# A change to a kernel

A Trainium2 kernel in raw Bass. Each change is traced through the code before it is run; then its result is given, and at the end why.

## The inputs

From the reference program:

~~~python
D_MODEL = 1024
BATCH = 1
SEQ = 512
DEPTH = 2
N_MIXERS = 2
N_A = (DEPTH + 1) // 2
N_B = DEPTH // 2
EPS = 1e-6
M_HEADS = 8
M_DV = D_MODEL // M_HEADS
M_DK = M_DV // 2
M_CHUNK = 128
GATE_CAP = 15.0
A_IN = 2 * M_HEADS * M_DK + 2 * D_MODEL + 2 * M_HEADS
G_CHUNK = 128
G_FFN = 4 * D_MODEL
G_HALF = G_FFN // 2
G_GROUP = 128
G_GROUPS = G_HALF // G_GROUP
FFN_HIDDEN = 4 * D_MODEL
DEPTH_2 = 1
Q_BLOCK = 128
H_A = 8
QK_NOPE = 128
QK_ROPE = 64
V_DIM = 128
Q_LORA = 256
KV_LORA = 128
ROPE_THETA = 10000.0
H_B = 16
KV_B = 4
GROUP = H_B // KV_B
HD_B = 64
WINDOW = 128
NUM_BUCKETS = 32
MAX_DISTANCE = 128
D_FF = 2816
CONV_W = 3
W_IN_SIZES = (Q_LORA, KV_LORA + QK_ROPE, H_B * HD_B, KV_B * HD_B, KV_B * HD_B, D_MODEL, D_MODEL)
W_IN_COLS = sum(W_IN_SIZES)
W_IN_SPLITS = tuple(int(s) for s in np.cumsum(W_IN_SIZES)[:-1])
_drawn_inputs = setup_inputs
def setup_inputs(seed=0):
    out = dict(first_inputs(seed))
    for name, value in second_inputs(seed + 1).items():
        if name != "x":
            out[name + "_2"] = value
    return out
def setup_inputs(seed=0):
    import zlib
    import numpy as np
    out = dict(_drawn_inputs(seed))
    spreads = {}
    factors = {'b_b_in': 7.853,
     'b_ln_g': 3.307,
     'b_ln_b': 8.0,
     'norm1_g_2': 5.248,
     'q_a_norm_g_2': 8.0,
     'kv_a_norm_g_2': 8.0,
     'sinks_2': 8.0,
     'conv_b_2': 19.99,
     'norm2_g_2': 7.882}
    for name, (base, spread) in spreads.items():
        noise = np.random.default_rng([zlib.crc32(name.encode()), seed]).standard_normal(out[name].shape)
        drawn = base * np.exp(spread * noise) if base else spread * noise
        out[name] = __import__('jax').numpy.asarray(drawn.astype(out[name].dtype))
    for name, factor in factors.items():
        out[name] = (out[name] * factor).astype(out[name].dtype)
    return out
~~~

## The kernel

This version passes the check below. Parts that the changes do not touch are left out, as marked.

~~~python
import math
from contextlib import ExitStack
import numpy as np
import concourse.bass as bass
from concourse import mybir
F32 = mybir.dt.float32
F32R = mybir.dt.float32r
I32 = mybir.dt.int32
ALU = mybir.AluOpType
ACT = mybir.ActivationFunctionType
AX = mybir.AxisListType.X
P = 128
S = 512
D = 1024
KB = D // P
NC = S // P
# ... lines 17 to 66 left out
def program(nc, A, out):
    ctx = ExitStack()
    with ctx:
# ... lines 70 to 75 left out
        for name, kb in (("X", 16), ("H", 32), ("G", 32), ("U", 32), ("Y", 16), ("RAW", 16), ("WHI", 16),
                         ("WLO", 16), ("AD", 8), ("T", 8), ("S2", 4), ("C", 4)):
# ... lines 78 to 89 left out
        def sem(name):
            if name not in sems:
                sems[name] = ctx.enter_context(nc.semaphore(name))
            return sems[name]
# ... lines 94 to 103 left out
        T = [at(f"tmp{i}", "T", [P, S], F32, i * 2048) for i in range(4)]
        sqa = at("sq_sum", "S2", [P, S])
        diag = at("diag", "S2", [P, S], F32, 2048)
        rs_sb = at("rs_sb", "C", [P, S])
# ... lines 108 to 111 left out
        bandm = at("t5_row_sb", "C", [WH, 512], F32, 2048)
# ... lines 113 to 115 left out
        ones = sm("ones", [P, P])
# ... lines 117 to 126 left out
        bank = [ctx.enter_context(nc.psum_tensor(f"bank{i}", [P, S], F32)) for i in range(8)]
# ... lines 128 to 139 left out
        qT = at("q_T", "G", [P, 4, S])
        kT = at("k_T", "G", [P, 4, S], F32, 8192)
        v_tok = at("v_tok", "G", [P, NC, D], F32, 16384)
# ... lines 143 to 166 left out
        s_old = mx("s_old", [P, 4, NC])
        n_bd = mx("n_bd", [P, 4, 2])
        den = mx("den", [P, 8])
# ... lines 170 to 175 left out
        C_bd = at("C_bd", "C", [P, 4, 256])
        kw = at("kw", "S2", [P, 4 * P])
# ... lines 178 to 206 left out
        cos = at("cos", "C", [P, S])
        sin = at("sin", "C", [P, S], F32, 2048)
# ... lines 209 to 216 left out
        pt = rt + [at(f"probs_t{i}", "C", [P, S], F32, i * 2048) for i in range(2)]
# ... lines 218 to 350 left out
        def _(pe):
            def evacuated(bk, q):
                pe.wait_ge(sem(f"evac{bk}"), q + 1)
            def tile(t, s, q, hi, lo, kc=KB, tok=False, ready=None):
# ... lines 355 to 357 left out
                for b in range(2):
                    evacuated(2 * s + b, q)
                    for half in range(2 if tok else 1):
                        for k in range(kc):
# ... lines 362 to 369 left out
                            else:
                                bs = slice(b * P, b * P + P)
# ... lines 372 to 376 left out
            def ada_mm(a, s):
                pe.wait_ge(sem("ada_summed"), a + 1)
                for j in range(2):
                    mm = pe.matmul(bank[4 + s][:, j:j + 1], acc[:, s, j * P:j * P + P],
                                   ones[:, 0:1], start=True, stop=True)
                mm.then_inc(sem("ada_mm"), 1)
            def stats(name, blocks, skip=lambda b: False):
                for b, sq in enumerate(blocks):
# ... lines 385 to 387 left out
                    for c in range(NC):
                        mm = pe.matmul(stat[:, c:c + 1], sq[:, c * P:c * P + P], ones[:, 0:1],
# ... lines 390 to 392 left out
            def spread(name, out=None, dg=None):
                pe.wait_ge(sem("diag_ready"), NI[name] + 1)
                pe.matmul(RS[:] if out is None else out, ones[:], (diag if dg is None else dg)[:],
                          start=True, stop=True).then_inc(sem("rs_ready"), 1)
            def sums(half, n, sq, first=True, last=True):
                pe.wait_ge(sem(f"sq_ready{half}"), n + 1)
                for c in range(2):
                    mm = pe.matmul(bank[4 * half][:, c:c + 1], sq[:, half * HALF + c * P:half * HALF + c * P + P],
                                   ones[:, 0:1], start=(first and c == 0), stop=(last and c == 1), skip_group_check=True)
# ... lines 402 to 405 left out
            def spread_half(half, n):
                pe.wait_ge(sem(f"diag_ready{half}"), n + 1)
                pe.matmul(bank[4 * half][:, 0:HALF], ones[:], diag[:, half * HALF:half * HALF + HALF],
                          start=True, stop=True).then_inc(sem(f"rs_ready{half}"), 1)
            def pair(t, q, hi, lo, ready=None, between=None):
                for half in range(2):
                    hs = slice(half * HALF, half * HALF + HALF)
                    for m in range(4):
# ... lines 414 to 418 left out
                        bs = slice(b * P, b * P + P)
# ... lines 420 to 422 left out
                            ab = [(wh[:, k, bs], hi[:, k, hs]), (wh[:, k, bs], lo[:, k, hs]), (wl[:, k, bs], hi[:, k, hs])]
                            for j, (x, y) in enumerate(ab):
                                mm = pe.matmul(bank[4 * half + m][:, hs], x, y, start=(k == 0 and j == 0),
                                               stop=(k == KB - 1 and j == 2))
                        mm.then_inc(sem("block_done" if half else "half_done"), 1)
                        if between:
                            between(half, m)
            def boundary(name, t, q, hi, lo, before_second=None):
                kb_ = BOUNDS[name]
                def between(half, m):
                    if half == 0 and m == 3 and before_second:
                        before_second()
                    if half and m == 0:
                        sums(0, 9 * kb_, sqa)
                    if half and m == 1:
                        spread_half(0, 2 * kb_)
                pair(t, q, hi, lo, between=between)
                if name != "out2":
                    x_sums(name, 0)
                sums(1, 9 * kb_, sqa)
                if name != "out2":
                    spread_half(0, 2 * kb_ + 1)
                spread_half(1, 2 * kb_)
            def second_norm(name):
                def between(half, m):
                    if half == 0 and m:
                        x_sums(name, 1, [range(2), range(2, 6), range(6, KB)][m - 1])
                    if half == 0 and m == 3:
                        spread_half(1, 2 * BOUNDS[name] + 1)
                return between
            def h_halves(name):
                return [(sem(f"h_ready{half}"), 8 * BOUNDS[name]) for half in range(2)]
            def mixer():
                bcast = lambda x: x.broadcast_to([8, P])
                pe.wait_ge(sem("gw_split"), 1)
                for c in range(NC):
                    for k in range(KB):
                        h_c, l_c = h_hi[:, k, c * P:c * P + P], h_lo[:, k, c * P:c * P + P]
                        for j, (x, y) in enumerate([(h_c, gw_hi[:, k]), (h_c, gw_lo[:, k]), (l_c, gw_hi[:, k])]):
                            mm = pe.matmul(bank[4][:, c * 16:c * 16 + 16], x, y, start=(k == j == 0),
                                           stop=(k == KB - 1 and j == 2))
                mm.then_inc(sem("gates_mm"), 1)
                for b in range(4):
                    evacuated(b, N0["a_out"] // 4)
                for c in range(NC):
                    for pair in range(4):
                        mm = pe.transpose(bank[c][:, pair * P:pair * P + P], kT[:, pair, c * P:c * P + P], ident)
                    mm.then_inc(sem("k_turned"), 1)
                pe.wait_ge(sem("gates_ready"), 1)
                for c in range(NC):
                    pe.transpose(bank[5][0:8, c * P:c * P + P], in_g[:, c], ident)
                    mm = pe.transpose(bank[6][0:8, c * P:c * P + P], log_f[:, c], ident)
                mm.then_inc(sem("gates_turned"), 1)
                pe.wait_ge(sem("nm_ready"), 1)
                for h in range(8):
                    if h < 4:
                        pe.wait_ge(sem("k_tok"), h + 1)
                    else:
                        pe.wait_ge(sem("nm_copied"), h - 3)
                    pe.matmul(bank[h % 4][:], bcast(ident[0:8, h:h + 1]), nm8[:], start=True, stop=True)\
                        .then_inc(sem("nm_mm"), 1)
                pe.wait_ge(sem("gate_funcs"), 3)
                for a, src in enumerate([s8, lf8, em8]):
                    for c in range(NC):
                        o = 64 + (a * NC + c) * 8
                        pe.transpose(bank[7][:, o:o + 8], src[:, c * P:c * P + P], ident[0:8, 0:8])
                for h in range(8):
                    r = 64 * (h % 2)
                    mm = pe.matmul(bank[7][r:r + 64, 160 + 4 * (h // 2):164 + 4 * (h // 2)],
# ... lines 492 to 501 stand in the diff
                            r = slice(64 * (h % 2), 64 * (h % 2) + 64)
# ... lines 503 to 516 stand in the diff
                            h = 2 * j + hg
                            pe.matmul(bank[4 + hg][:, j * P:j * P + P], T[hg][:, j * P:j * P + P],
                                      v_tok[:, c, h * P:h * P + P], start=True, stop=True)
# ... lines 520 to 534 stand in the diff
                            pe.wait_ge(sem("m_gated"), 2 * c + hg)
# ... lines 536 to 541 stand in the diff
            for i, rows in enumerate(ROWS):
                n = sum(k for _, k in rows)
                mm = pe.transpose(bank[4][:, c0:c0 + n], rows_sb[i][0:n, :], ident[0:n, 0:n])
                c0 += n
            mm.then_inc(sem("cols_ready"), 1)
            pe.wait_ge(sem("ones_set"), 1)
            pe.wait_ge(sem("x_in"), 16 * NC)
            for b in range(KB):
                if b >= 4:
                    pe.wait_ge(sem("x_copied"), b - 3)
                for c in range(NC):
                    mm = pe.transpose(bank[b % 4][:, c * P:c * P + P], x_tok[:, c, b * P:b * P + P], ident)
                mm.then_inc(sem("x_turned"), 1)
                if b:
                    stats("x0", [T[k % 2] for k in range(KB)], lambda k, b=b: k != b - 1)
            stats("x0", [T[k % 2] for k in range(KB)], lambda k: k != KB - 1)
            for a in range(ADA_HEAD):
                ada_mm(a, a % 2)
            spread("x0")
            def a_in(i0, tok):
                def body(i):
                    for s in range(2):
                        tile(2 * (i + i0) + s, s, i + i0, h_hi, h_lo, tok=tok,
                             ready=[(sem("h_ready"), 0)] if s == 0 and i0 == 0 else None)
                        ada_mm(ADA_HEAD + 2 * (i + i0) + s, s)
                loop(pe, 2, body)
            a_in(0, False)
            a_in(2, True)
            a_in(4, False)
            mixer()
            t0, q0 = T0["a_out"], N0["a_out"] // 4
            pe.wait_ge(sem("mix_out"), 2 * NC)
            for i in range(2):
                tile(t0 + i, i % 2, q0 + i // 2, h_hi, h_lo, ready=None)
                ada_mm(20 + i, i % 2)
            pe.wait_ge(sem("t5_in"), 48)
            pe.matmul(bank[6][0:WH, :], relb[:], onehot[:], start=True, stop=True).then_inc(sem("t5_mm"), 1)
            def last_ada():
                for i in range(2, 4):
                    ada_mm(20 + i, i % 2)
                pe.wait_ge(sem("ada_added"), 1)
            boundary("a_out", t0 + 2, q0 + 1, h_hi, h_lo, before_second=last_ada)
            def ffn(name, first, ada):
                t0, q0 = T0[name], N0[name] // 4
                def group(g, ada=ada, last=False, after=None):
                    if after:
                        pair(t0, q0, h_hi, h_lo, after, second_norm(after))
                    for j in range(2 if after else 0, 6 if last else 8):
                        up = j < 4
                        ready = None
                        if j == 4:
                            ready = [(sem("ffn_g"), G0[name] + 4 + 8 * g)]
                        tile(t0 + 8 * g + j, j % 2, q0 + 4 * g + j // 2, h_hi if up else g_hi, h_lo if up else g_lo,
                             ready=ready)
                        if ada and (not last or j < 2):
                            ada_mm(22 + 8 * g + j, j % 2)
                group(0, after=first)
                with pe.Fori(1, 3) as g:
                    group(g)
                group(3, last=True)
                boundary(name, t0 + 30, q0 + 15, g_hi, g_lo)
            ffn("ffn0", "a_out", True)
            t0, q0 = T0["b_in"], N0["b_in"] // 4
            norm = second_norm("ffn0")
            for half in range(2):
                for s in range(2):
                    m = 2 * s + half
                    if half == 0:
                        pe.wait_ge(sem("split_done"), t0 + s + 1)
                    evacuated(m, q0)
# ... lines 612 to 653 left out
            pair(t0, q0, h_hi, h_lo, "ffn1", second_norm("ffn1"))
# ... lines 655 to 663 left out
            for c in range(NC):
                mm = pe.matmul(bank[4][:, c:c + 1], T[2][:, c * P:c * P + P], ones[:, 0:1], start=(c == 0),
# ... lines 666 to 704 left out
            def la_scores(u):
# ... lines 706 to 708 left out
                r = slice(64 * (h % 2), 64 * (h % 2) + 64)
                cs = slice(c * P, c * P + P)
                pe.matmul(bank[4 + u % 4][:], qn[:, h, cs], kn[:, h, :], start=True, stop=False)
                pe.matmul(bank[4 + u % 4][:], qr[r, h // 2, cs], krope[r, 0, :], start=False, stop=True)\
# ... lines 713 to 739 left out
            def wa_scores(u):
# ... lines 741 to 744 left out
                r = slice(64 * (h % 2), 64 * (h % 2) + 64)
# ... lines 746 to 798 left out
        def _(act):
# ... lines 800 to 816 left out
            def y_square(m, y, hs=slice(0, S)):
# ... lines 818 to 823 left out
            def boundary(name, u, q, y, shift):
                kb_ = BOUNDS[name]
                two = name != "out2"
                hs = [slice(half * HALF, half * HALF + HALF) for half in range(2)]
# ... lines 828 to 862 left out
                    rs_out(1, 2 * kb_)
                    hi(0, range(KB))
                    x_squares(1, range(KB))
                    rs_out(1, 2 * kb_ + 1)
                else:
                    hi(0, range(4))
                    y_square(2, y[2], hs[1])
                    hi(0, range(4, KB))
                    y_square(3, y[3], hs[1])
                    step_end(u, 1, q)
                    rs_out(1, 2 * kb_)
                hi(1, range(KB))
            act.wait_ge(sem("cols_copied"), 1)
            act.activation(c_act[:], col("c", 0, KB), ACT.Silu).then_inc(sem("c_act"), 1)
            for b in range(KB):
                act.wait_ge(sem("x_turned"), b + 1)
                act.activation(X[:, b], bank[b % 4][:], ACT.Copy).then_inc(sem("x_copied"), 1)
                act.wait_ge(sem("x_copied"), b + 1)
                if b >= 2:
                    act.wait_ge(sem("sq_used"), b - 1)
                else:
                    act.wait_ge(sem("cols_ready"), 1)
                act.activation(T[b % 2][:], X[:, b], ACT.Square).then_inc(sem("sq_ready"), 1)
            for s in range(2):
                act.wait_ge(sem(f"tile_in{s}"), 16)
                act.activation(w_hi[s][:], raw[s][:], ACT.Copy).then_inc(sem("hi_done"), 1)
            ada_in(ADA_HEAD, 0, ADA_HEAD)
            h_split(0)
            def a_in(i, kind, i0):
                for s in range(2):
                    q = i + i0
                    for b in range(2):
                        done(s, b, q)
                        src = bank[2 * s + b]
                        m = 2 * s + b
                        if kind == "q":
                            x = act.activation(qT[:, m], src[:], ACT.Copy)
                        elif kind == "k":
                            x = act.activation(kT[:, m], src[:], ACT.Copy, scale=DK ** -0.5)
                        elif kind == "v":
                            x = act.activation(v_tok[:, 2 * b:2 * b + 2, bass.ds((2 * i + s) * 256, 256)],
                                               src[:].rearrange("p (c n) -> p c n", c=2), ACT.Copy)
                        else:
                            x = act.activation(gate_o[:, bass.ds(4 * i + m, 1), :].rearrange("p a n -> p (a n)"),
                                               src[:], ACT.Sigmoid)
                        x.then_inc(sem(f"evac{2 * s + b}"), 1)
                    step_end(q, s, q)
                    ada_in(9 + 2 * q + s, 0, 9 + 2 * q + s)
            a_in(0, "q", 0)
            a_in(0, "k", 1)
            loop(act, 2, lambda i: a_in(i, "v", 2))
            loop(act, 2, lambda i: a_in(i, "o", 4))
            act.wait_ge(sem("gates_in"), 32)
            act.activation(gw_hi[:], gw_raw[:], ACT.Copy).then_inc(sem("gw_hi"), 1)
            for c in range(NC):
                act.wait_ge(sem("k_turned"), c + 1)
                act.activation(k_tok[:, c], bank[c][:], ACT.Copy).then_inc(sem("k_tok"), 1)
            act.wait_ge(sem("gate_args"), 1)
            act.activation(gate_t[:], gate_z[:], ACT.Tanh, scale=1.0 / CAP).then_inc(sem("gate_funcs"), 1)
            act.wait_ge(sem("gate_args"), 2)
            act.activation(neg_abs[:], neg_abs[:], ACT.Exp)
            act.drain()
            act.activation(ln1p[:], neg_abs[:], ACT.Ln, bias=1.0).then_inc(sem("gate_funcs"), 1)
            for h in range(8):
                act.wait_ge(sem("nm_mm"), h + 1)
                act.activation(neg_m[:, h].rearrange("p c t -> p (c t)"), bank[h % 4][:], ACT.Copy)\
                   .then_inc(sem("nm_copied"), 1)
            act.wait_ge(sem("gate_args"), 3)
            act.activation(lf8[:], lf8[:], ACT.Exp)
            act.activation(em8[:], em8[:], ACT.Exp)
# ... lines 933 to 946 stand in the diff
            u0, q0 = T0["a_out"] // 2, N0["a_out"] // 4
            for i in range(2):
                y_squares(i, [Y[:, 2 * i + b] for b in range(2)])
                step_end(u0, i, q0)
                ada_in(21 + i, 0, 21 + i)
            for i in range(2, 4):
                ada_in(21 + i, int(i == 3), 21 + i if i < 3 else 0)
            boundary("a_out", u0 + 1, q0 + 1, [Y[:, b] for b in range(4, KB)], 24)
            act.wait_ge(sem("t5_row"), 1)
            act.dma_start(t5_dram, bandm[:].unsqueeze(1).broadcast_to([WH, P, 512])).then_inc(sem("t5_out"), 16)
            def ffn(name, ada, shift):
                u0, q0 = T0[name] // 2, N0[name] // 4
                def hidden(m, j, ready, hs=slice(0, S), out_of=None, evac=True):
                    act.wait_ge(*ready)
                    t, i = T[m][:, hs], (bank[m] if out_of is None else bank[out_of])
                    r = act.activation(t, i[:, hs], ACT.Relu)
                    if evac:
                        r.then_inc(sem(f"evac{m}"), 1)
                    act.drain()
                    act.activation(t, t, ACT.Square)
                    act.drain()
                    act.activation(g_hi[:, 2 * j + m % 2, hs], t, ACT.Copy).then_inc(sem("ffn_ghi"), 1)
                def group(g, ada=ada, last=False, first=False):
                    if first:
                        for half in range(2):
                            for m in range(4):
                                ready = ((sem("block_done"), 4 * q0 + m + 1) if half
                                         else (sem("half_done"), PAIRS[name + " first"] + m + 1))
                                hidden(m, m // 2, ready, slice(half * HALF, half * HALF + HALF), 4 * half + m, half == 1)
                                if half and m % 2:
                                    step_end(u0, m // 2, q0)
                    for j in range(2 if first else 0, 6 if last else 8):
                        s, q = j % 2, q0 + 4 * g + j // 2
                        if last and j >= 4:
                            y_squares(s, [Y[:, 2 * (j - 4) + b] for b in range(2)])
                        if j < 4:
                            for b in range(2):
                                act.wait_ge(sem("ffn_g"), G0[name] + 8 * g + 2 * j + b + 1)
                                hidden(2 * s + b, j, (sem("block_done"), 4 * q + 2 * s + b + 1))
                        step_end(u0 + 4 * g + j // 2, s, q)
                        if ada and (not last or j < 1):
                            ada_in(23 + 8 * g + j, 1, 8 * g + j - 1)
                group(0, first=True)
                with act.Fori(1, 3) as g:
                    group(g)
                group(3, last=True)
                boundary(name, u0 + 15, q0 + 15, [Y[:, b] for b in range(4, KB)], shift)
            ffn("ffn0", True, 48)
            u0, q0 = T0["b_in"] // 2, N0["b_in"] // 4
            def v_gelu(i, s, b):
                m = 2 * s + b
                act.wait_ge(sem(f"evac{m}"), q0 + i + 2)
                act.activation(v_all[:, 2 * b:2 * b + 2, bass.ds((2 * i + s) * 256, 256)],
                               T[m][:].rearrange("p (c n) -> p c n", c=2), ACT.Gelu).then_inc(sem("v_gelu"), 1)
            for b in range(2):
                for s in range(2):
                    v_gelu(0, s, b)
                    if b:
                        w_split(u0, s, 4 * q0 + s + 3)
            with act.Fori(1, 4) as i:
                for s in range(2):
                    for b in range(2):
                        v_gelu(i, s, b)
                    step_end(u0 + i, s, q0 + i)
            def b_in_u(i):
                for s in range(2):
                    for b in range(2):
                        m = 2 * s + b
                        done(s, b, q0 + 4 + i)
                        act.activation(u_T[:, bass.ds(4 * i + m, 1), :].rearrange("p a n -> p (a n)"), bank[m][:],
# ... lines 1017 to 1033 left out
            for i in range(4):
# ... lines 1035 to 1047 left out
                if i == 0:
                    for half in range(2):
                        hs = slice(half * HALF, half * HALF + HALF)
                        for m in range(4):
# ... lines 1052 to 1055 left out
                            rows = slice(0, 64 if m == 3 else P)
# ... lines 1057 to 1109 left out
            for u in range(units + LA_LAG):
                if u < units:
# ... lines 1112 to 1114 left out
                    act.activation(T[u % 4][:], bank[4 + u % 4][:], ACT.Exp, bias=soft[:, 0, u % 8:u % 8 + 1], scale=scale,
# ... lines 1116 to 1120 left out
            for u in range(4, units + WA_LAG):
# ... lines 1122 to 1124 left out
                if h < WH and c == 0:
                    act.wait_ge(sem("wa_max"), h + 1)
                    i0 = 4 * (h % 2)
                    for k in range(NC):
                        n, i = 256 if k in (0, NC - 1) else SPAN, i0 + k
                        act.activation(wa_p[:, i, 0:n], wa_p[:, i, 0:n], ACT.Exp, bias=soft[:, 0, i:i + 1],
                                       accum_out=soft[:, 1, i:i + 1])
                    act.activation(soft[:, 3, i0:i0 + 4], soft[:, 0, i0:i0 + 4], ACT.Exp, bias=sink[:, h:h + 1])
# ... lines 1133 to 1176 left out
        def _(dve):
# ... lines 1178 to 1219 left out
            def boundary(name, q, y, add, y_gain_, gain, shift):
                kb_ = BOUNDS[name]
                two = name != "out2"
                hs = [slice(half * HALF, half * HALF + HALF) for half in range(2)]
# ... lines 1224 to 1353 left out
            dve.memset(ones[:], 1.0)
# ... lines 1355 to 1370 left out
            def a_in(i, i0=0, gate=False):
                for s in range(2):
                    if i0 == 0 and isinstance(i, int) and i == 0 and s == 0:
                        ada_sum(ADA_HEAD, 0, ada_raw, (sem("ada_in"), 16))
                    else:
                        ada(ADA_HEAD + 2 * (i + i0) + s, s)
                    if gate:
                        for b in range(2):
                            m = 2 * s + b
                            dve.wait_ge(sem(f"evac{m}"), i + i0 + 2)
                            x = gate_o[:, bass.ds(4 * i + m, 1), :].rearrange("p a n -> p (a n)")
                            dve.tensor_scalar(x, x, V[:, bass.ds(COL["a_hnorm_g"] + 4 * i + m, 1)], None, ALU.mult)
                    w_rest(i + i0, s)
            a_in(0)
            loop(dve, 3, lambda i: a_in(i, 1))
            loop(dve, 2, lambda i: a_in(i, 4, True))
            ada_add(19, 1)
            dve.wait_ge(sem("gw_hi"), 1)
            dve.tensor_tensor(gw_lo[:], gw_raw[:], f32(gw_hi[:]), ALU.subtract).then_inc(sem("gw_split"), 1)
            dve.memset(C_bd[:], 0.0)
            dve.memset(n_bd[:], 0.0)
            dve.memset(m_prev[:, 0:1], 0.0)
            dve.wait_ge(sem("gates_mm"), 1)
            dve.tensor_tensor(gate_z[:], bank[4][:, 0:64].rearrange("p (c g) -> p c g", c=NC),
                              b_if[:].unsqueeze(1).broadcast_to([P, NC, 16]), ALU.add).then_inc(sem("gate_args"), 1)
            dve.wait_ge(sem("gate_funcs"), 1)
            dve.tensor_scalar(gate_t[:], gate_t[:], CAP, None, ALU.mult)
            dve.drain()
            f = gate_t[:, :, 8:16]
            dve.tensor_copy(in_g[:], gate_t[:, :, 0:8])
            dve.scalar_tensor_tensor(neg_abs[:], f, -1.0, f, ALU.mult, ALU.min).then_inc(sem("gate_args"), 1)
            dve.wait_ge(sem("gate_funcs"), 2)
            dve.scalar_tensor_tensor(log_f[:], f, 0.0, ln1p[:], ALU.min, ALU.subtract)
            dve.drain().then_inc(sem("gates_ready"), 1)
            dve.wait_ge(sem("gates_turned"), 1)
            dve.tensor_copy(s8[:], bank[5][0:8, :])
            dve.tensor_copy(lf8[:], bank[6][0:8, :])
            dve.drain()
            for c in range(NC):
                cs = slice(c * P, c * P + P)
                dve.tensor_tensor_scan(b8[:, cs], ones[0:8, :], lf8[:, cs], 0.0, ALU.mult, ALU.add)
            dve.drain()
            dve.tensor_tensor(s8[:], s8[:], b8[:], ALU.subtract)
            for c in range(NC):
                cs = slice(c * P, c * P + P)
                e = c * P + P - 1
                dve.drain()
                dve.tensor_tensor_scan(m8[:, cs], ones[0:8, :], s8[:, cs], m_prev[:, c:c + 1], ALU.mult, ALU.max)
                dve.drain()
                dve.tensor_tensor(m_prev[:, c + 1:c + 2], b8[:, e:e + 1], m8[:, e:e + 1], ALU.add)
            dve.drain()
            dve.tensor_scalar(nm8[:], m8[:], -1.0, None, ALU.mult).then_inc(sem("nm_ready"), 1)
            dve.scalar_tensor_tensor(em8[:], b8[:], -1.0, m8[:], ALU.mult, ALU.subtract)
            for c in range(NC):
                cs = slice(c * P, c * P + P)
                dve.tensor_scalar(lf8[:, cs], m8[:, cs], -1.0, m_prev[:, c:c + 1], ALU.mult, ALU.add)
            dve.drain()
            for c in range(NC):
                dve.tensor_copy(s_old8[:, c:c + 1], lf8[:, c * P + P - 1:c * P + P])
            dve.drain().then_inc(sem("gate_args"), 1)
            dve.wait_ge(sem("tok_mm"), 1)
            dve.tensor_copy(tok3[:].rearrange("p a c h -> p (a c h)"), bank[7][:, 64:160])
            dve.tensor_copy(s_old[:].rearrange("p a c -> p (a c)"), bank[7][:, 160:176])
            dve.wait_ge(sem("nm_copied"), 8)
            dve.tensor_copy(neg_m_last[:], neg_m[:, :, :, P - 1])
            dve.drain()
            dve.tensor_tensor(w_k[:], tok3[:, 0], neg_m_last[:].rearrange("p h c -> p c h"), ALU.add)\
               .then_inc(sem("gate_args"), 1)
            nm = neg_m[:].rearrange("p h c t -> p (h c) t")
            dve.tensor_tensor(nm, nm, keep_neg.unsqueeze(1).broadcast_to([P, 32, P]), ALU.add)
# ... lines 1441 to 1481 stand in the diff
                                          tok3[:, 1, c, hg:8:2].unsqueeze(2).broadcast_to([P, 4, P]), ALU.mult)
                    dve.tensor_tensor(den[:], bank[7][:, 200:208], tok3[:, 1, c], ALU.mult)
# ... lines 1484 to 1494 stand in the diff
                dve.tensor_tensor(den2[:], den2[:], tok3[:, 2, c], ALU.max)
                dve.drain()
                dve.reciprocal(rden[:], den2[:])
                for hg in range(2):
                    dve.wait_ge(sem("m_sq"), 2 * c + hg + 1)
                    dve.tensor_reduce(msq[:, hg:8:2], v4(bank[4 + hg]), AX, ALU.add)
                dve.drain()
                dve.tensor_tensor(msv[:], msq[:], rden[:], ALU.mult)
                dve.drain()
# ... lines 1504 to 1509 stand in the diff
                for hg in range(2):
# ... lines 1511 to 1516 stand in the diff
                       .then_inc(sem("m_gated"), 1)
                for hg in range(2):
                    dve.wait_ge(sem("m_hi"), 2 * c + hg + 1)
                    dve.tensor_tensor(h_lo[:, hg:8:2, cs], v4(T[2 + hg]), f32(h_hi[:, hg:8:2, cs]),
                                      ALU.subtract).then_inc(sem("mix_out"), 1)
            u0, q0 = T0["a_out"] // 2, N0["a_out"] // 4
            for i in range(2):
                if i == 0:
                    ada_sum(20, 0, ada_raw, (sem("ada_in"), 16 * 13))
                else:
                    ada(21, 1)
                for b in range(2):
                    y_block(i, b, q0, Y[:, 2 * i + b], False, True, i == b == 0)
                w_rest(u0, i)
            dve.wait_ge(sem("t5_mm"), 1)
            dve.tensor_tensor(bandm[:], bank[6][0:WH, :], bandm[:], ALU.add).then_inc(sem("t5_row"), 1)
            ada(22, 0)
            ada(23, 1)
            ada_add(23, 1)
            dve.drain().then_inc(sem("ada_added"), 1)
            y_gain(0, 0, 1, 16)
            h_gain(1, 0, 2, 32)
            y_gain(1, 0, 3, 40)
            dve.drain()
            boundary("a_out", q0 + 1, [Y[:, b] for b in range(4, KB)], False, ycol[:, 0], hcol[:, 1], 24)
            def ffn(name, with_ada, y_gain_, gain, shift):
                u0, q0 = T0[name] // 2, N0[name] // 4
                dve.memset(Y[:], 0.0)
                dve.drain()
                def rest(m, j, n_hi, hs=slice(0, S)):
                    dve.wait_ge(sem("ffn_ghi"), n_hi)
                    y = 2 * j + m % 2
                    return dve.tensor_tensor(g_lo[:, y, hs], T[m][:, hs], f32(g_hi[:, y, hs]), ALU.subtract)
                def group(g, last=False, first=False):
                    if first:
                        for half in range(2):
                            for m in range(4):
                                r = rest(m, m // 2, GHI0[name] - 4 + 4 * half + m + 1, slice(half * HALF, half * HALF + HALF))
                                if half:
                                    r.then_inc(sem("ffn_g"), 1)
                                if half and m % 2:
                                    w_rest(u0, m // 2)
                    for j in range(2 if first else 0, 6 if last else 8):
                        s, q = j % 2, q0 + 4 * g + j // 2
                        if with_ada and (not last or j < 2):
                            if first and j == 2:
                                ada_sum(24, 0, ada_raw, (sem("ada_in"), 16 * 17))
                            else:
                                ada(22 + 8 * g + j, s)
                        if with_ada and last and j == 2:
                            ada_add(47, 1)
                        for b in range(2):
                            if j < 4:
                                rest(2 * s + b, j, GHI0[name] + 8 * g + 2 * j + b + 1).then_inc(sem("ffn_g"), 1)
                            else:
                                y = 2 * (j - 4) + b
                                y_block(s, b, q, Y[:, y], True, last, y == 0)
                        w_rest(u0 + 4 * g + j // 2, s)
                group(0, first=True)
                with dve.Fori(1, 3) as g:
                    group(g)
                group(3, last=True)
                if with_ada:
                    h_gain(2, 1, 0, 48 + 8)
                    y_gain(2, 1, 1, 48 + 16)
                    h_gain(3, 1, 2, 48 + 32)
                    y_gain(3, 1, 3, 48 + 40)
                    dve.drain()
                boundary(name, q0 + 15, [Y[:, b] for b in range(4, KB)], True, y_gain_, gain, shift)
# ... lines 1586 to 1822 left out
        def _(pool):
# ... lines 1824 to 1826 left out
            def boundary(name, t):
                kb_ = BOUNDS[name]
                hs = slice(HALF, S)
                def half_power(half, n):
                    pool.wait_ge(sem(f"var_ready{half}"), n + 1)
                    c = slice(2 * half, 2 * half + 2)
# ... lines 1833 to 1853 left out
            for c in range(NC):
                pool.wait_ge(sem("m_var"), c + 1)
# ... lines 1856 to 1873 left out
def constants():
    eye = np.eye(P, dtype=np.float32)
    upper = np.triu(np.ones((P, P), np.float32))
# ... lines 1877 to 1906 left out
~~~

## The check

Each version is built for the chip and then run in the instruction-level simulator with its race detector on. The run must end, and the outputs must be finite and agree with the reference within bounds. A version can fail by a data race, a semaphore race, a deadlock, NaN or inf, wrong values, a read of memory that it has not written, or a refusal by the build. The simulator fills memory that was never written with NaN and refuses most reads of bytes that still belong to an earlier tile. The race detector takes semaphore waits and drains, with what follows from them, as order. Queue order serves between TensorE's matmuls and transposes, except in the row-tile case below; on another engine it does not order a compute instruction's write after an earlier compute instruction's read, whatever the distance. It also counts as data races, when nothing orders them, two engines on one PSUM bank and 32-partition quadrant, reads included; two matmuls from different row tiles of one tiling mode into one bank and quadrant; and two Pool instructions in which different Q7 cores both read or both write the same 16 partitions, the cores being counted from each operand's start partition. A wait on an engine's compute instruction covers its earlier compute instructions. Most reads of SBUF or PSUM bytes last written under another tensor's name are refused, padding included.

## Change 1, to the kernel above

~~~diff
--- before.py
+++ after.py
@@ -492,10 +492,10 @@
                                    ident[0:8, h:h + 1].broadcast_to([8, 64]), s_old8[:], start=True, stop=True)
                 mm.then_inc(sem("tok_mm"), 1)
                 pe.wait_ge(sem("nm_copied"), 8)
-                for c in range(NC):
+                def scores(c):
                     cs = slice(c * P, c * P + P)
-                    if c:
-                        pe.wait_ge(sem("m_cupd"), c)
+                    if c >= 2:
+                        pe.wait_ge(sem("m_cupd"), c - 1)
                     for hg in range(2):
                         for j in range(4):
                             h = 2 * j + hg
@@ -503,14 +503,21 @@
                             mm = pe.matmul(bank[hg][:, j * P:j * P + P], kT[r, h // 2, cs], qT[r, h // 2, cs],
                                            start=True, stop=True)
                         mm.then_inc(sem("m_st"), 1)
+                def from_state(c):
+                    pe.wait_ge(sem("m_cupd"), c)
+                    pe.wait_ge(sem("m_den"), c)
+                    for pair in range(4):
+                        for hg in range(2):
+                            pe.matmul(bank[2 + hg][:, pair * P:pair * P + P], qT[:, pair, c * P:c * P + P],
+                                      C_bd[:, pair, hg * P:hg * P + P], start=True, stop=True)
+                        mm = pe.matmul(bank[7][:, 200 + 2 * pair:202 + 2 * pair], qT[:, pair, c * P:c * P + P],
+                                       n_bd[:, pair, :], start=True, stop=True)
+                    mm.then_inc(sem("m_qc"), 1)
+                def numerator(c):
                     if c:
-                        for pair in range(4):
-                            for hg in range(2):
-                                pe.matmul(bank[2 + hg][:, pair * P:pair * P + P], qT[:, pair, cs],
-                                          C_bd[:, pair, hg * P:hg * P + P], start=True, stop=True)
-                            mm = pe.matmul(bank[7][:, 200 + 2 * pair:202 + 2 * pair], qT[:, pair, cs], n_bd[:, pair, :],
-                                           start=True, stop=True)
-                        mm.then_inc(sem("m_qc"), 1)
+                        pe.wait_ge(sem("m_var"), c)
+                    if c < NC - 1:
+                        pe.wait_ge(sem("m_cupd"), c + 1)
                     for hg in range(2):
                         pe.wait_ge(sem("m_p"), 2 * c + hg + 1)
                         for j in range(4):
@@ -520,15 +527,18 @@
                             mm = pe.matmul(bank[7][:, 216 + h:217 + h], T[hg][:, j * P:j * P + P], ones[:, 0:1],
                                            start=True, stop=True)
                         mm.then_inc(sem("m_num"), 1)
-                    if c < NC - 1:
-                        pe.wait_ge(sem("m_kw"), c + 1)
-                        pe.wait_ge(sem("m_p"), 2 * c + 2)
-                        for pair in range(4):
-                            k_p = kw[:, pair * P:pair * P + P]
-                            pe.matmul(bank[pair // 2][:, (pair % 2) * 256:(pair % 2) * 256 + 256], k_p,
-                                      v_tok[:, c, pair * 256:pair * 256 + 256], start=True, stop=True)
-                            mm = pe.matmul(bank[7][:, 224 + pair:225 + pair], k_p, ones[:, 0:1], start=True, stop=True)
-                        mm.then_inc(sem("m_kv"), 1)
+                def to_state(c):
+                    pe.wait_ge(sem("m_kw"), c + 1)
+                    pe.wait_ge(sem("m_p"), 2 * c + 2)
+                    if c:
+                        pe.wait_ge(sem("m_den"), c)
+                    for pair in range(4):
+                        k_p = kw[:, pair * P:pair * P + P]
+                        pe.matmul(bank[pair // 2][:, (pair % 2) * 256:(pair % 2) * 256 + 256], k_p,
+                                  v_tok[:, c, pair * 256:pair * 256 + 256], start=True, stop=True)
+                        mm = pe.matmul(bank[7][:, 224 + pair:225 + pair], k_p, ones[:, 0:1], start=True, stop=True)
+                    mm.then_inc(sem("m_kv"), 1)
+                def turn_hh(c):
                     for hg in range(2):
                         pe.wait_ge(sem("m_hh"), 2 * c + hg + 1)
                         if c or hg:
@@ -536,6 +546,18 @@
                         for j in range(4):
                             mm = pe.transpose(bank[6][:, j * P:j * P + P], T[2 + hg][:, j * P:j * P + P], ident)
                         mm.then_inc(sem("m_turned"), 1)
+                scores(0)
+                to_state(0)
+                numerator(0)
+                for c in range(NC):
+                    if c + 1 < NC:
+                        scores(c + 1)
+                        from_state(c + 1)
+                    if c + 1 < NC - 1:
+                        to_state(c + 1)
+                    turn_hh(c)
+                    if c + 1 < NC:
+                        numerator(c + 1)
             pe.wait_ge(sem("cst_in"), 16)
             pe.wait_ge(sem("rows_in"), 16 * sum(len(r) for r in ROWS))
             c0 = 0
@@ -933,14 +955,14 @@
             act.activation(s_old8[:], s_old8[:], ACT.Exp).then_inc(sem("gate_funcs"), 1)
             act.wait_ge(sem("gate_args"), 4)
             act.activation(w_k[:], w_k[:], ACT.Exp).then_inc(sem("gate_funcs"), 1)
-            for c in range(NC):
-                for hg in range(2):
-                    act.wait_ge(sem("m_a"), 2 * c + hg + 1)
-                    act.activation(T[hg][:], T[hg][:], ACT.Exp).then_inc(sem("m_e"), 1)
-                for hg in range(2):
+            for c in range(-1, NC):
+                for hg in range(2 if c >= 0 else 0):
                     act.wait_ge(sem("m_t"), 2 * c + hg + 1)
                     act.activation(bank[4 + hg][:], T[2 + hg][:], ACT.Square).then_inc(sem("m_sq"), 1)
-                for hg in range(2):
+                for hg in range(2 if c + 1 < NC else 0):
+                    act.wait_ge(sem("m_a"), 2 * c + hg + 3)
+                    act.activation(T[hg][:], T[hg][:], ACT.Exp).then_inc(sem("m_e"), 1)
+                for hg in range(2 if c >= 0 else 0):
                     act.wait_ge(sem("m_gated"), 2 * c + hg + 1)
                     act.activation(h_hi[:, hg:8:2, c * P:c * P + P],
                                    T[2 + hg][:].rearrange("p (h t) -> p h t", h=4), ACT.Copy).then_inc(sem("m_hi"), 1)
@@ -1441,41 +1463,43 @@
             dve.drain()
             dve.wait_ge(sem("gate_funcs"), 4)
             v4 = lambda t: t[:].rearrange("p (h t) -> p h t", h=4)
-            for c in range(NC):
-                cs = slice(c * P, c * P + P)
+            def decay(c):
                 for hg in range(2):
                     hs = slice(hg, 8, 2)
-                    if c:
-                        dve.wait_ge(sem("m_num"), 2 * c - 1 + hg)
                     dve.tensor_tensor(v4(T[hg]), neg_m[:, hs, c, :], tok3[:, 0, c, hs].unsqueeze(2).broadcast_to([P, 4, P]),
                                       ALU.add).then_inc(sem("m_a"), 1)
                 if c < NC - 1:
-                    if c:
-                        dve.wait_ge(sem("m_kv"), c)
                     dve.tensor_tensor(kw[:].rearrange("p (h d) -> p h d", h=8), k_tok[:, c].rearrange("p (h d) -> p h d", h=8),
                                       w_k[:, c].unsqueeze(2).broadcast_to([P, 8, DK]), ALU.mult).then_inc(sem("m_kw"), 1)
+            def decayed(c):
                 for hg in range(2):
                     dve.wait_ge(sem("m_e"), 2 * c + hg + 1)
                     dve.wait_ge(sem("m_st"), 2 * c + hg + 1)
                     dve.tensor_tensor(T[hg][:], bank[hg][:], T[hg][:], ALU.mult).then_inc(sem("m_p"), 1)
-                if c < NC - 1:
-                    dve.wait_ge(sem("m_kv"), c + 1)
-                    for pair in range(4):
-                        for i in range(2):
-                            r = slice(64 * i, 64 * i + 64)
-                            new = bank[pair // 2][r, (pair % 2) * 256 + i * P:(pair % 2) * 256 + i * P + P]
-                            C = C_bd[r, pair, i * P:i * P + P]
-                            nn, n_new = n_bd[r, pair, i:i + 1], bank[7][r, 224 + pair:225 + pair]
-                            if c == 0:
-                                dve.tensor_copy(C, new)
-                                dve.tensor_copy(nn, n_new)
-                            else:
-                                so = s_old[r, pair, c:c + 1]
-                                dve.scalar_tensor_tensor(C, C, so, new, ALU.mult, ALU.add)
-                                dve.scalar_tensor_tensor(nn, nn, so, n_new, ALU.mult, ALU.add)
-                    dve.drain().then_inc(sem("m_cupd"), 1)
+            def state(c):
+                dve.wait_ge(sem("m_kv"), c + 1)
+                for pair in range(4):
+                    for i in range(2):
+                        r = slice(64 * i, 64 * i + 64)
+                        new = bank[pair // 2][r, (pair % 2) * 256 + i * P:(pair % 2) * 256 + i * P + P]
+                        C = C_bd[r, pair, i * P:i * P + P]
+                        nn, n_new = n_bd[r, pair, i:i + 1], bank[7][r, 224 + pair:225 + pair]
+                        if c == 0:
+                            dve.tensor_copy(C, new)
+                            dve.tensor_copy(nn, n_new)
+                        else:
+                            so = s_old[r, pair, c:c + 1]
+                            dve.scalar_tensor_tensor(C, C, so, new, ALU.mult, ALU.add)
+                            dve.scalar_tensor_tensor(nn, nn, so, n_new, ALU.mult, ALU.add)
+                dve.drain().then_inc(sem("m_cupd"), 1)
+            decay(0)
+            decayed(0)
+            state(0)
+            for c in range(NC):
+                cs = slice(c * P, c * P + P)
                 dve.wait_ge(sem("m_num"), 2 * c + 2)
                 if c:
+                    dve.drain()
                     dve.wait_ge(sem("m_qc"), c)
                     for hg in range(2):
                         dve.tensor_tensor(v4(T[2 + hg]), v4(bank[2 + hg]),
@@ -1484,11 +1508,13 @@
                     dve.drain()
                     for hg in range(2):
                         dve.tensor_tensor(T[2 + hg][:], T[2 + hg][:], bank[4 + hg][:], ALU.add).then_inc(sem("m_t"), 1)
-                    dve.tensor_tensor(den[:], den[:], bank[7][:, 216:224], ALU.add)
+                    dve.tensor_tensor(den[:], den[:], bank[7][:, 216:224], ALU.add).then_inc(sem("m_den"), 1)
                 else:
                     for hg in range(2):
                         dve.tensor_copy(T[2 + hg][:], bank[4 + hg][:]).then_inc(sem("m_t"), 1)
-                    dve.tensor_copy(den[:], bank[7][:, 216:224])
+                    dve.tensor_copy(den[:], bank[7][:, 216:224]).then_inc(sem("m_den"), 1)
+                if c + 1 < NC:
+                    decay(c + 1)
                 dve.drain()
                 dve.scalar_tensor_tensor(den2[:], den[:], -1.0, den[:], ALU.mult, ALU.max)
                 dve.drain()
@@ -1504,6 +1530,8 @@
                 dve.tensor_tensor(msv[:], msv[:], rden[:], ALU.mult)
                 dve.drain()
                 dve.tensor_scalar(msv[:], msv[:], 1.0 / DV, EPS, ALU.mult, ALU.add).then_inc(sem("m_var"), 1)
+                if c + 1 < NC:
+                    decayed(c + 1)
                 dve.wait_ge(sem("m_pow"), c + 1)
                 dve.tensor_tensor(rden[:], rden[:], rms8[:], ALU.mult)
                 dve.drain()
@@ -1511,6 +1539,8 @@
                     dve.tensor_tensor(v4(T[2 + hg]), v4(T[2 + hg]),
                                       rden[:, hg:8:2].unsqueeze(2).broadcast_to([P, 4, P]), ALU.mult)\
                        .then_inc(sem("m_hh"), 1)
+                if c + 1 < NC - 1:
+                    state(c + 1)
                 for hg in range(2):
                     dve.wait_ge(sem("m_turned"), 2 * c + hg + 1)
                     dve.tensor_tensor(v4(T[2 + hg]), v4(bank[6]), gate_o[:, hg:8:2, cs], ALU.mult)\
~~~

### Trace

1. The diff, hunk by hunk.
 - PE, hunks 1 to 3: the chunk loop becomes `scores` (banks 0, 1; `m_st`), `from_state` (banks 2, 3, bank 7 columns 200:208; `m_qc`), `numerator` (banks 4, 5, bank 7 216:224; `m_num`), `to_state` (banks 0, 1, bank 7 224:228; `m_kv`) and `turn_hh` (bank 6; `m_turned`), with new waits on `m_den`, `m_var` and `m_cupd`.
 - PE, hunk 4: the order becomes scores(0), to_state(0), numerator(0), then a skewed loop.
 - ACT, hunk 5: Exp of chunk c+1 sits between the squares and the `h_hi` copies of chunk c.
 - DVE, hunks 6 to 9: `decay` (T[0], T[1], `kw`), `decayed` and `state` are split out and run one chunk ahead. `m_den` is new, a drain is added, and the waits on `m_num` and `m_kv` inside decay go.

2. Prologue by hand. DVE decay(0) gives `m_a` 1, 2 and `m_kw` 1. ACT at c=-1 waits `2 * c + hg + 3` = 1, 2 and gives `m_e` 1, 2. PE scores(0) gives `m_st` 1, 2. DVE decayed(0) gives `m_p` 1, 2. PE to_state(0) needs `m_kw` 1 and `m_p` 2, and gives `m_kv` 1. DVE state(0) gives `m_cupd` 1. PE numerator(0) waits for that and gives `m_num` 2. No cycle exists here.

3. Trip c=0. DVE passes `m_num` 2, gives `m_t` 1, 2 and `m_den` 1, then decay(1): `m_a` 3, 4 and `m_kw` 2. ACT squares on `m_t` 1, 2, then takes Exp on `m_a` 3, 4, giving `m_e` 3, 4. DVE reduces after `m_sq` 1, 2 and gives `m_var` 1. PE scores(1) gives `m_st` 3, 4; from_state(1) needs `m_cupd` 1 and `m_den` 1. DVE decayed(1) gives `m_p` 4, so to_state(1) gives `m_kv` 2. DVE receives `m_pow` 1 and gives `m_hh` 1, 2; state(1) passes on `m_kv` 2 and gives `m_cupd` 2. Could state(1) wait on something behind turn_hh(0)? No: to_state(1) is issued before turn_hh(0). turn_hh(0) and the gating alternate through `m_turned` 1, `m_gated` 1, `m_turned` 2. numerator(1) then has `m_var` 1, `m_cupd` 2 and `m_p` 4.

4. Trip c=1 repeats this with `m_st` 6, `m_qc` 2, `m_kv` 3, `m_cupd` 3, `m_num` 6. At c=2, scores(3) gives `m_st` 8, from_state(3) needs `m_cupd` 3 and `m_den` 3, no to_state or state runs, and numerator(3) needs `m_var` 3. At c=3 DVE needs `m_num` 8 and `m_qc` 3, both reached; ACT skips Exp and PE runs turn_hh(3). Each of these counts is raised by one engine in the printed lines, and the sequence ends.

5. Banks 0 and 1. Can scores(2) overwrite a result that state(1) still reads, since its own wait is only `m_cupd` >= 1? numerator(1), issued earlier on PE, has already waited for `m_cupd` 2. Likewise scores(1) is behind numerator(0) with `m_cupd` 1, and scores(3) behind numerator(2) with 3. to_state(c) overwrites scores(c) only after `m_p` 2c+2, when DVE has read both banks. In scores, `h = 2 * j + hg` gives bank 0 only rows 0:64 and bank 1 only rows 64:128, so one bank never receives two row tiles from one call; the full-height matmuls are separated from them by those waits.

6. Bank 7 holds three column ranges, and the Trainium skill (PSUM) makes any two engines on one bank and quadrant collide, disjoint columns included. PE writers are from_state, to_state and numerator; the DVE readers are the `den` lines and `state`.
 - state(0) runs while PE stands at numerator(0)'s `m_cupd` 1.
 - The `den` copy of c=0 ends at `m_den` 1, for which from_state(1) waits; scores(1) before it touches only banks 0 and 1.
 - state(1) runs while PE may be in turn_hh(0), bank 6, and is then held by numerator(1)'s `m_cupd` 2.
 - At c=1 both `den` reads run after `m_num` 4; PE may be in scores(2), then stops at from_state(2)'s `m_den` 2. c=2 is the same with 3.
 The 200:208 data survive to_state(1) and numerator(1): `start=True` clears bits over the bank, not data, and no group is left open because every matmul has start and stop.

7. Banks 2 to 6. from_state(2) overwrites banks 2, 3 after `m_den` 2; the DVE reads of them precede that increment. numerator(c) overwrites banks 4, 5 after `m_var` c, which follows both reductions and, through `m_sq`, both ACT squares. The ACT square of bank 4 may run with the DVE read of bank 5, different banks. Bank 6: turn_hh waits `m_gated` before every reuse. During turn_hh(0), DVE reads bank 6 only after `m_turned`.

8. SBUF reuse. decay(c+1) has lost its own `m_num` wait: may it overwrite T[0], T[1] while numerator(c) reads them? The trip opens with `dve.wait_ge(sem("m_num"), 2 * c + 2)`, which closes it. Its lost `m_kv` wait for `kw`: state(c) has waited `m_kv` c+1 before decay(c+1) in every case, since state(1) runs in trip 0 and state(2) in trip 1. The in-place DVE access in decayed(c) is ordered before decay(c+1) by `m_p`, PE, `m_num`.

9. `C_bd` and `n_bd`: could state(1) update them under from_state(1)? state waits `m_kv` 2, incremented by to_state(1), which PE issues after from_state(1); TensorE matmuls complete in program order per the skill's tensor-engine page. from_state(1) therefore reads the state after chunk 0, and from_state(3) after chunk 2, as before. The decay factor remains `s_old[..., c:c + 1]`, so the recurrence is unchanged.

10. DVE against itself, since queue order does not order a write after a read. The `h_lo` line reads T[2], T[3] last in a trip and the next trip writes them: the new `dve.drain()` under `if c:` separates them. `rden` is read by the T multiply and rewritten by reciprocal a trip later, with drains between. The product into `rden` follows the drain after `msv`. `den` is written before decay(c+1) and read after the following drain. T[2], T[3] are rewritten by gating after `m_turned`, which follows `m_hh`.

11. ACT and Pool. Squares read T[2], T[3] before DVE scales them, by the `m_sq` waits. The moved Exp touches only T[0], T[1], ordered by `m_a` and `m_e`. `msv` and `rms8` keep the `m_var`/`m_pow` handshake; Pool's lines between are left out. `m_pow` is still awaited before `rms8` is read, and `msv` is rewritten only a trip later.

12. Operands keep their shapes and memories; `m_den` is obtained through `sem`, which creates it. No buffer is added, and names used in the functions are parameters or local. Whether an unseen DVE line uses the names `decay` or `state` cannot be told.

13. The riskiest access is PE's early from_state(c+1) into bank 7 while DVE reads denominators there. The `m_den` wait closes it, and numerator's `m_cupd` wait closes the matching case for state. No cycle, race or changed value was found; the forecast is a pass.

Verdict before the run: it passes the check (chance of passing: 90 in 100).

### Result

The version passed the check.

## Why change 1 passed

A near version failed with a data race:

~~~text
PsumBankConflict: PSUM bank conflict (core 0): DVE READ(bank7) and the earlier PE WRITE(bank7) both use PSUM bank 7, partitions 0-31, and nothing orders them: the earlier instruction is PE instruction #1049 and engine DVE is only synchronized with PE instructions through #1041.
Prior Instruction I-1497 :  PE Matmult out=[dt.float32@bank7_set+222:[[512, 128], [1, 1]]] in=[dt.float32@ones_85_set:[[128, 128], [1, 1]], dt.float32@tmp0_62_set+384:[[512, 128], [1, 128]]] start_tensor_calc=True stop_tensor_calc=True tile_size=(128, 128) tile_position=(0, 0)  update:S[m_num]++1
[cut]
~~~

From that version to this one:

~~~diff
--- before.py
+++ after.py
@@ -506,7 +506,5 @@
                 def from_state(c):
                     pe.wait_ge(sem("m_cupd"), c)
-                    if c > 1:
-                        pe.wait_ge(sem("m_t"), 2 * c)
-                        pe.wait_ge(sem("m_den"), c)
+                    pe.wait_ge(sem("m_den"), c)
                     for pair in range(4):
                         for hg in range(2):
@@ -519,5 +517,5 @@
                     if c:
                         pe.wait_ge(sem("m_var"), c)
-                    if 1 <= c < NC - 1:
+                    if c < NC - 1:
                         pe.wait_ge(sem("m_cupd"), c + 1)
                     for hg in range(2):
@@ -1502,4 +1500,5 @@
                 dve.wait_ge(sem("m_num"), 2 * c + 2)
                 if c:
+                    dve.drain()
                     dve.wait_ge(sem("m_qc"), c)
                     for hg in range(2):
~~~

The riskiest place is bank 7 in the first chunk. PE issues `to_state(0)` and then `numerator(0)`, while DVE's `state(0)` waits only for `m_kv` 1 and reads `bank[7][r, 224 + pair:225 + pair]`. `numerator(0)` writes columns 216 to 223 of the same bank. In this version `if c < NC - 1:` makes it wait for `m_cupd` 1, which follows the drain after `state(0)`'s reads.

The near version had `if 1 <= c < NC - 1:`, so chunk 0 skipped that wait. Its message names a PE write at `bank7_set+222` that updates `m_num`: 216 + h with h = 6, the last head of hg 0. DVE was synchronized only through #1041, and #1049 is eight later, which is four heads with two matmuls each. The DVE read is therefore likely one of `state(0)`'s, since any `den` read stands behind a wait on `m_num`; the message does not name the line. The repair also makes `from_state(1)` wait for `m_den` 1, which the near version skipped under `if c > 1:`, and adds a `dve.drain()`; the message reports on neither.

The kernel before the change also let PE reach the numerator of chunk 0 early, but there it came before the state matmuls. `state` waited for `m_kv`, which followed the numerator on PE, and the next chunk waited for `m_cupd`.

The deciding rule, that two engines on one bank and quadrant conflict even on disjoint columns, is in the Trainium skill's PSUM page, and the message applies it.

The trace in hindsight. The forecast was right. Step 6 decided it: "state(0) runs while PE stands at numerator(0)'s `m_cupd` 1" is the order whose absence the message reports. The near version also lacked the `m_den` 1 wait of step 6's second point and the drain of step 10. The recount agrees: chunk 1 ends with `m_num` 4, chunk 2 with `m_num` 6 and `m_kv` 3, and `m_cupd` ends at 3. Step 11 rested partly on left-out Pool lines around `m_pow`, and step 12 left open whether unseen DVE lines use the names `decay` or `state`; the pass settles both for the simulator. Behaviour on a chip is not run.

To carry over. When matmuls are reordered so that a consumer on another engine is released before later matmuls into the same PSUM bank, check each trip, the first included, for a wait that holds those matmuls until the reads end, even where the columns are disjoint.
